# A change to a kernel

A Trainium2 kernel in raw Bass. Each change is traced through the code before it is run; then its result is given, and at the end why.

## The inputs

From the reference program:

~~~python
D_MODEL = 1024
BATCH = 1
SEQ = 2048
DEPTH = 2
GRID_W = 64
CTX_LEN = 256
D_MIX = 1024
FOUR_GROUPS = 4
FOUR_DIM = 64
D_FOUR = FOUR_GROUPS * FOUR_DIM
NA_HEADS = 6
NA_HEAD_DIM = 64
D_NA = NA_HEADS * NA_HEAD_DIM
NA_KH = 8
NA_KW = 16
GLA_HEADS = 4
GLA_DK = 48
GLA_DV = 96
D_GLA_K = GLA_HEADS * GLA_DK
D_GLA_V = GLA_HEADS * GLA_DV
GLA_RANK = 16
GLA_TAU = 16.0
GLA_CHUNK = 64
ROPE_BASE = 10000.0
EPS = 1e-6
IN_SIZES = (D_FOUR, D_FOUR, D_NA, D_NA, D_NA, D_NA, D_GLA_K, D_GLA_K, D_GLA_V, D_GLA_V, GLA_RANK, GLA_RANK)
D_IN = sum(IN_SIZES)
IN_SPLITS = tuple(int(s) for s in np.cumsum(IN_SIZES)[:-1])
_first_inputs = first_inputs
_narrow_inputs = first_inputs
DEPTH_2 = 1
N_HEADS = 8
HEAD_DIM = 64
ATTN_WIDTH = N_HEADS * HEAD_DIM
DILATIONS = ((128, 1), (512, 4), (2048, 16))
BLK = 128
ROPE_THETA = 10000.0
GMLP_GROUPS = 4
GMLP_WIDTH = D_MODEL // 2
GMLP_GROUP_DIM = GMLP_WIDTH // GMLP_GROUPS
CHUNK = 128
IN_COLS = 4 * ATTN_WIDTH + 3 * GMLP_WIDTH
def setup_inputs(seed=0):
    out = dict(first_inputs(seed))
    for name, value in second_inputs(seed + 1).items():
        if name != "x":
            out[name + "_2"] = value
    return out
def setup_inputs(seed=0):
    import zlib
    import numpy as np
    out = dict(_drawn_inputs(seed))
    spreads = {}
    factors = {'ctx': 3.016,
     'q_norm_2': 8.0,
     'k_norm_2': 8.0,
     'ln_v_g_2': 5.587,
     'ln_v_b_2': 6.109,
     'b_spatial_2': 2.918,
     'g_ple_2': 2.861,
     'b_ple_gate_2': 2.991}
    for name, (base, spread) in spreads.items():
        noise = np.random.default_rng([zlib.crc32(name.encode()), seed]).standard_normal(out[name].shape)
        drawn = base * np.exp(spread * noise) if base else spread * noise
        out[name] = __import__('jax').numpy.asarray(drawn.astype(out[name].dtype))
    for name, factor in factors.items():
        out[name] = (out[name] * factor).astype(out[name].dtype)
    return out
~~~

## The kernel

This version passes the check below. Parts that the changes do not touch are left out, as marked.

~~~python
import math
import numpy as np
import concourse.bass as bass
from concourse import mybir
from contextlib import contextmanager
F32 = mybir.dt.float32
F32R = mybir.dt.float32r
I32 = mybir.dt.int32
ALU = mybir.AluOpType
ACT = mybir.ActivationFunctionType
AX = mybir.AxisListType
D = 1024
KC = D // 128
LX, LC = 2048, 256
LT = LX + LC
NT = LT // 128
NX = LX // 128
DEPTH = 2
EPS = 1e-6
D_FOUR, D_NA, D_GK, D_GV = 256, 384, 192, 384
# ... lines 21 to 24 left out
GH, GDK, GDV, RANK, CH = 4, 48, 96, 16, 64
NCH = LT // CH
CM = 12
TM = 1024 + D_NA + D_GV
# ... lines 29 to 35 left out
class Phase:
    def __init__(self, nc, name):
        self.nc, self.name = nc, name
    def sb(self, name, shape, dt=F32):
        return self.nc.alloc_sbuf_tensor(f"{self.name}_{name}", list(shape), dt)
    def ps(self, name, shape=(128, 512)):
        return self.nc.alloc_psum_tensor(f"{self.name}_{name}", list(shape), F32)
    def sem(self, name):
        return self.nc.alloc_semaphore(f"{self.name}_{name}")
class Split:
    def __init__(self, alloc, name, shape):
        self.hi, self.lo = alloc(f"{name}_hi", shape, F32R), alloc(f"{name}_lo", shape, F32R)
# ... lines 48 to 55 left out
def phase(nc, name):
    with nc.cleanup_on_exit():
        yield Phase(nc, name)
def bcast_rows(row_ap, n, parts=128):
    return row_ap.rearrange("(a n) -> a n", a=1).to_broadcast([parts, n])
class FirstTokens:
    def __init__(self, P, nc, area, src, eps):
        self.nc, self.eps = nc, eps
        self.xb = [x.rearrange("p (t d) -> p t d", t=2) for x in (area[:, 0:2 * D], area[:, 2 * D:4 * D])]
        self.ss = P.sb("ss", [128, 2, 4])
        self.x_in = [P.sem(f"x_in{j}") for j in range(3)]
        self.ss_ok, self.xn_ok = P.sem("ss_ok"), P.sem("xn_ok")
        self.src = src
    def load(self, sp, h):
        g, t = h // 2, 4 * (h // 2 % 4) + 2 * (h % 2)
        sp.dma_start(self.xb[h % 3], self.src(g).rearrange("(t p) d -> p t d", p=128)[:, t:t + 2, :]).then_inc(self.x_in[h % 3], 16)
    def squares(self, act, h, out):
# ... lines 73 to 76 left out
        act.activation(self.ss[:, h % 2, 2:4], self.ss[:, h % 2, 0:2], ACT.Sqrt, scale=1.0 / D, bias=self.eps[:, 0:1]).then_inc(self.ss_ok, 1)
# ... lines 78 to 85 left out
def ada_phase(nc, io, keep, tokens):
    with phase(nc, "ada") as P:
# ... lines 88 to 96 left out
        c_in, b_in, c_ok, rows_ok, cols_ok, mm_ok = [P.sem(s) for s in ("c_in", "b_in", "c_ok", "rows_ok", "cols_ok", "mm_ok")]
        wv = io["w_ada"].rearrange("l (k p) n -> l k p n", p=128)
        with nc.Block() as block:
            @block.sync
            def _(sp):
                sp.dma_start(cs[:, :, :], io["cT"]).then_inc(c_in, 16)
# ... lines 103 to 106 left out
                for r in range(2):
                    sp.dma_start(brow[r:r + 1, :], io["b_ada"][0:1, 0:2 * D]).then_inc(b_in, 16)
                sp.dma_start(nw[:, :], io["norm_wT"][0:1, :, :].rearrange("a p k -> p (a k)")).then_inc(b_in, 16)
            @block.scalar
            def _(act):
                act.wait_ge(c_in, 16)
# ... lines 113 to 130 left out
            def _(dve):
# ... lines 132 to 134 left out
                dve.wait_ge(b_in, 48)
# ... lines 136 to 146 left out
def rank_rows(io):
    flat = io["branch"].rearrange("a t c -> (a t c)")
    return flat[4 * 128 * LT:4 * 128 * LT + 2 * RANK * LT].rearrange("(d r t) -> d r t", d=2, t=LT)
def decay_sums(io, hh, d):
    flat = io["branch"].rearrange("a t c -> (a t c)")
    return flat[0:4 * 128 * LT].rearrange("(x p t) -> x p t", p=128, t=LT)[2 * hh + d, :, :]
class Rotation:
    def __init__(self, P, nc, io, tables, chunks):
        self.nc, self.io, self.chunks = nc, io, chunks
        self.cs, self.sn = tables[:, 0:LX], tables[:, LX:2 * LX]
        self.perm = P.sb("perm", [128, 128])
        (self.perm_in, self.table_in, self.rot_mm, self.rot_ok) = [P.sem(n) for n in (
            "perm_in", "table_in", "rot_mm", "rot_ok")]
        self.rank_out = [P.sem(f"rank_out{j}") for j in range(2)]
    def plan(self, blocks, bank):
        self.bank = bank
        self.at = {n: r for r, n in enumerate(n for n, (c, a, b) in enumerate(blocks) if c in self.chunks and a < LX)}
        self.rank = {n: r for r, n in enumerate(n for n, (c, a, b) in enumerate(blocks) if c == self.chunks[0])}
    def load(self, sp):
        sp.dma_start(self.perm[:, :], self.io["rope_perm"]).then_inc(self.perm_in, 16)
        for x, t in enumerate((self.cs, self.sn)):
            sp.dma_start(t, self.io["rope_cs"][:, x, :]).then_inc(self.table_in, 16)
    def store_ranks(self, sp, n, a, b, z):
        r = self.rank[n]
        for d in range(2):
            sp.dma_start(rank_rows(self.io)[d, :, a:b], z[64 * d + GDK:64 * d + GDK + RANK, 0:b - a]).then_inc(self.rank_out[r % 2], 16)
    def turn(self, pe, n, z):
        r = self.at[n]
# ... lines 175 to 178 left out
        self.nc.tensor.matmul(self.bank[r % 2][:, :], self.perm[:, :], z[:, :], start=True, stop=True).then_inc(self.rot_mm, 1)
    def dve(self, dve, n, a, z):
        nc, r = self.nc, self.at[n]
        t = self.bank[r % 2]
# ... lines 183 to 188 left out
        nc.vector.tensor_tensor(t[:, :], t[:, :], self.sn[:, a:a + 512], ALU.mult)
        dve.drain()
        nc.vector.tensor_tensor(z[:, :], z[:, :], t[:, :], ALU.add).then_inc(self.rot_ok, 1)
# ... lines 192 to 198 stand in the diff
        self.acc = area[:, 1536:2560].rearrange("p (s n) -> p s n", s=2)
        self.ones = P.sb("mones", [128, 1])
        self.pick = P.sb("mpick", [128, 2, 2])
        self.brow = area[0:2, 2560:3072]
        self.grow = area[0:2, 3072:3584]
        self.bt = area[64:64 + 2 * KC, 2560:2560 + 128]
        self.bc = P.sb("mbc", [128, 2 * KC])
        self.nw = P.sb("mnw", [128, KC])
        self.sums = P.ps("msums", (128, 1024))
        self.cols, self.rows = self.sums[:, 0:512], self.sums[:, 512:1024]
        self.w_in = [P.sem(f"mw_in{j}") for j in range(3)]
        (self.w_used, self.one_ok, self.b_in, self.col_in, self.acc_ok, self.red_mm, self.row_ok, self.g_out) = [P.sem(n) for n in (
            "mw_used", "mone_ok", "mb_in", "mcol_in", "macc_ok", "mred_mm", "mrow_ok", "mg_out")]
    def pool(self, pool):
        io, D2 = self.io, 2 * D
# ... lines 214 to 216 left out
        for j, (l, c0) in enumerate(self.chunks):
            if j < self.NG:
                if j >= 1:
                    pool.wait_ge(self.row_ok, j)
                    pool.dma_start(gate_rows(io, self.chunks[j - 1][0])[:, self.chunks[j - 1][1] - D2:self.chunks[j - 1][1] - D2 + 512],
                                   self.grow[:, :]).then_inc(self.g_out, 16)
                for r in range(2):
                    pool.dma_start(self.brow[r:r + 1, :], io["b_ada"][l:l + 1, c0:c0 + 512]).then_inc(self.b_in, 16)
# ... lines 225 to 229 left out
            if j == self.NG:
                pool.wait_ge(self.row_ok, self.NG)
                pool.dma_start(gate_rows(io, 1)[:, 512:D], self.grow[:, :]).then_inc(self.g_out, 16)
        pool.wait_ge(self.g_out, 16 * self.NG)
# ... lines 234 to 260 left out
    def step(self, dve, j, k):
        nc, i = self.nc, KC * j + k
        if k == 0 and j >= 1:
            dve.wait_ge(self.red_mm, j)
        dve.wait_ge(self.w_in[i % 3], 16 * (i // 3 + 1))
        for s in range(2):
            if k == 0:
                last = nc.vector.tensor_scalar(self.acc[:, s, :], self.w[i % 3][:, :], self.keep["cs"][:, k, s:s + 1], None, ALU.mult)
            else:
                last = nc.vector.scalar_tensor_tensor(self.acc[:, s, :], self.w[i % 3][:, :], self.keep["cs"][:, k, s:s + 1],
                                                      self.acc[:, s, :], ALU.mult, ALU.add)
        last.then_inc(self.w_used, 1)
        if k == KC - 1:
            dve.drain().then_inc(self.acc_ok, 1)
        else:
            dve.drain()
    def row(self, dve, j):
        dve.wait_ge(self.red_mm, j + 1)
        dve.wait_ge(self.b_in, 32 * (j + 1))
        if j >= 1:
            dve.wait_ge(self.g_out, 16 * j)
        self.nc.vector.tensor_tensor(self.grow[:, :], self.rows[0:2, :], self.brow[:, :], ALU.add).then_inc(self.row_ok, 1)
    def reduced(self, n):
        j, p = (n - self.start) // self.period - 1, (n - self.start) % self.period
# ... lines 285 to 295 stand in the diff
        nc.vector.tensor_copy(bc[:, :], self.cols[:, 4 * KC:6 * KC])
        dve.drain()
        for s in range(2):
# ... lines 299 to 303 left out
def norm_transpose(P, nc, src, hT, ident, eps, groups, scale_of, shift_of, ahead=None, normed=False):
# ... lines 305 to 309 left out
    tp = [P.ps(f"ntp{b}") for b in range(4)]
# ... lines 311 to 319 left out
    with nc.Block() as block:
# ... lines 321 to 346 left out
        def _(act):
            for g, n in enumerate(groups):
# ... lines 349 to 355 left out
                act.activation(ss[:, g % 2, 4:4 + n], ss[:, g % 2, 0:n], ACT.Sqrt,
                               scale=1.0 / D, bias=eps[:, 0:1]).then_inc(ss_ok, 1)
# ... lines 358 to 412 left out
def norm_project_cm(P, nc, tokens, hT, ident, scale_of, shift_of, normed, ahead, w, dst, ends, area, rotation, mod=None):
# ... lines 414 to 434 left out
    with nc.Block() as block:
        @block.sync
        def _(sp):
# ... lines 438 to 441 left out
            def load(c):
                if c >= 2:
                    sp.wait_ge(w_ok, c - 1)
                sp.dma_start(raw[c % 2][:, :, :], w(c)).then_inc(w_in[c % 2], 16)
# ... lines 446 to 452 left out
            def store(n):
                c, a, b = blocks[n]
                if n in rotation.at:
                    sp.wait_ge(rotation.rot_ok, rotation.at[n] + 1)
# ... lines 457 to 459 left out
            for n, (c, a, b) in enumerate(blocks):
# ... lines 461 to 466 left out
                elif n == first[c] and c + 1 == NC:
                    sp.wait_ge(rotation.rot_ok, len(rotation.at))
# ... lines 469 to 596 left out
        def _(act):
            def evac(h):
                for kk in (1, 3):
# ... lines 600 to 602 left out
                    for j in range(2):
                        k = 2 * kk + j
                        act.activation(tm[1 + kk // 2][:, j, :], tp[1][:, 256 * j:256 * (j + 1)], ACT.Identity, scale=scale_of(k, h // 2), bias=shift_of(k, h // 2))
                    act.drain().then_inc(tp_act, 1)
                    act.activation(hT.hi[:, 2 * kk:2 * kk + 2, cols(h)], tm[1 + kk // 2], ACT.Copy).then_inc(hi_act, 1)
                    if kk == 1 and not normed and 1 <= h < NH - 1:
                        tokens.squares(act, h + 1, mod.sums)
# ... lines 610 to 619 left out
class FirstChunk:
    def __init__(self, P, src, width):
        self.raw = P.sb("traw", [128, KC, 512])
        self.w_in = P.sem("tw_in")
        self.src, self.width = src, width
    def load(self, sp):
        sp.dma_start(self.raw[:, :, 0:self.width], self.src).then_inc(self.w_in, 16)
# ... lines 627 to 675 stand in the diff
        act.activation(s, s, ACT.Exp, scale=-1.0)
        act.drain()
        act.activation(s, s, ACT.Ln, bias=1.0).then_inc(self.ln_ok, 1)
    def dve(self, dve, u):
        hh, d, a, w = self.place(u)
# ... lines 681 to 690 left out
def project_tm(P, nc, hT, first, w, dst, widths, funcs, tiles, heads=None, spatial=None, decays=None):
    n_chunks, width = len(funcs), max(widths)
    at = [sum(tiles[:c]) for c in range(n_chunks + 1)]
# ... lines 694 to 696 left out
    acc = [P.ps(f"tacc{b}") for b in range(3)]
# ... lines 698 to 700 left out
    units = {n: u for u, n in enumerate(at[c] + t for c in range(n_chunks) if funcs[c] is None for t in range(tiles[c]))}
    mm_ok, ev = [P.sem(s) for s in ("tmm_ok", "tev")]
    with nc.Block() as block:
        @block.sync
        def _(sp):
# ... lines 706 to 710 left out
            def load(c):
                sp.wait_ge(lo_dve, KC // 2 * c)
                sp.wait_ge(lo_pool, KC // 2 * c)
                sp.dma_start(raw[:, :, 0:widths[c]], w(c)).then_inc(w_in, 16)
# ... lines 715 to 734 left out
        def _(pe):
            for c in range(n_chunks):
                for t in range(tiles[c]):
# ... lines 738 to 748 left out
                    pe.drain().then_inc(mm_ok, 1) if t == tiles[c] - 1 else last.then_inc(mm_ok, 1)
# ... lines 750 to 808 left out
class Neighbourhood:
    def __init__(self, P, last):
        self.last = last
        self.q = P.sb("q", [128, 3, LX if last else LT])
        self.kk = P.sb("k", [128, 3, LT])
        self.t2 = P.sb("t2", [128, NA_H, 15, GRID])
        self.ti = P.sb("ti", [128, NA_H, 9 * GRID + LC])
        self.cmask = P.sb("cmask", [128, GRID])
        self.pad = P.sb("pad", [90, 128])
        self.q_in, self.k_in, self.pad_ok, self.pad_in, self.pad_out, self.t_in, self.z_ok = [P.sem(s) for s in (
            "q_in", "k_in", "pad_ok", "pad_in", "pad_out", "t_in", "tz_ok")]
# ... lines 820 to 825 left out
    def load_tokens(self, eng, io):
        eng.dma_start(self.q[:, :, :], io["zcm"][2:5, :, 0:LX if self.last else LT].rearrange("c p t -> p c t")).then_inc(self.q_in, 16)
        eng.dma_start(self.kk[:, :, :], io["zcm"][5:8, :, :].rearrange("c p t -> p c t")).then_inc(self.k_in, 16)
# ... lines 829 to 839 left out
    def scale(self, nc, pool):
        pool.wait_ge(self.z_ok, 1)
        pool.wait_ge(self.q_in, 16)
        for c in range(3):
            nc.gpsimd.tensor_scalar(self.q[:, c, :], self.q[:, c, :], NA_D ** -0.5, None, ALU.mult)
    def bias(self, nc, dve):
# ... lines 846 to 857 left out
def fourier_phase(nc, l, io, keep, na):
    with phase(nc, f"four{l}") as P:
# ... lines 860 to 880 left out
        with nc.Block() as block:
            @block.sync
            def _(sp):
                sp.dma_start(dch[:, :, :, :], io["dft_ch"]).then_inc(w_in, 16)
                sp.dma_start(wf[:, :, :], io["w_four"][l:l + 1, :, :, :].rearrange("a p k n -> p (a k) n")).then_inc(w_in, 16)
                sp.dma_start(fx[:, :, 0:LF], io["zcm"][0:2, :, 0:LF].rearrange("c p t -> p c t")).then_inc(fx_in, 16)
# ... lines 887 to 962 left out
            def _(dve):
# ... lines 964 to 969 left out
                na.bias(nc, dve)
# ... lines 971 to 976 left out
            def _(act):
                for t in range(1, NAB, 2):
                    act.wait_ge(ab_mm, t + 1)
                    act.activation(ab[:, t, :], acc[3][:, :], ACT.Copy).then_inc(ab_act, 1)
                for t in range(N2):
                    act.wait_ge(y_mm, t + 1)
# ... lines 983 to 989 stand in the diff
        s_sb = [P.sb(f"s{j}", [128, 832]) for j in range(3)]
        pt = [P.sb(f"pt{j}", [128, 2, 7, 128]) for j in range(2)]
# ... lines 992 to 994 left out
        o = [P.sb(f"o{j}", [128, D_NA]) for j in range(2)]
        sp_ps = [P.ps(f"sp{j}", (128, 1024)) for j in range(2)]
        tpa, tpb = P.ps("tpa"), P.ps("tpb")
        ops, otp = P.ps("ops"), P.ps("otp")
        (v_in, s_mm, m_ok, e_ok, ta_mm, tb_mm, ta_ev, tb_ev, pv_mm, ot_ev, back_mm, pz_ok, o_ev) = [P.sem(s) for s in (
            "v_in", "s_mm", "m_ok", "e_ok", "ta_mm", "tb_mm", "ta_ev", "tb_ev", "pv_mm", "ot_ev", "back_mm", "pz_ok", "o_ev")]
        o_out = [P.sem(f"o_out{j}") for j in range(2)]
        tiles = []
        for i in range(ROWS // 2):
            w0 = min(max(2 * i - 4, 0), ROWS - KH)
            inner = 2 <= i < ROWS // 2 - 2
            tiles.append((128 * i, w0, 9 if inner else 8, w0 - 2 * i + 7, inner))
        for i in range(0 if na.last else LC // 128):
            tiles.append((LX + 128 * i, 0, 0, 0, False))
        units = [(i, h) for i in range(len(tiles)) for h in range(NA_H)]
# ... lines 1010 to 1012 left out
        def key_tiles(i):
            _, w0, nr, _, _ = tiles[i]
# ... lines 1015 to 1020 left out
        with nc.Block() as block:
            @block.sync
# ... lines 1023 to 1028 stand in the diff
                    sp.wait_ge(o_out[j], 16 * (len(tiles) // 2))
            @block.tensor
            def _(pe):
                def score_pair(p):
                    i, c = units[2 * p][0], units[2 * p][1] // 2
                    tok, w0, nr, _, _ = tiles[i]
# ... lines 1035 to 1038 left out
                    for a, b, k0 in spans:
                        for h in range(2):
                            last = nc.tensor.matmul(sp_ps[h][:, a:b], q[64 * h:64 * h + 64, c, tok:tok + 128],
                                                    kk[64 * h:64 * h + 64, c, k0:k0 + b - a], start=True, stop=True)
# ... lines 1043 to 1078 left out
                pe.wait_ge(na.k_in, 16)
                score_pair(0)
                for p in range(NP + 2):
# ... lines 1082 to 1087 left out
                    if p == 1:
                        pe.wait_ge(v_in, 16)
# ... lines 1090 to 1095 left out
            def _(dve):
                def softmax_max(n):
# ... lines 1098 to 1103 left out
                    ps, ss, m = sp_ps[h % 2], s_sb[n % 3], st[:, i % 2, h, :]
# ... lines 1105 to 1108 left out
                    if nr:
                        bias = t2[:, h, b0:b0 + nr, :].rearrange("p r c -> p (r c)")
# ... lines 1111 to 1147 left out
            def _(act):
                def exps(n):
                    i, h = units[n]
                    w = tiles[i][2] * GRID + 256
# ... lines 1152 to 1155 left out
                    act.activation(s_sb[n % 3][:, 0:w], s_sb[n % 3][:, 0:w], ACT.Exp, scale=-1.0, bias=m[:, 1:2],
# ... lines 1157 to 1163 left out
                for n in range(NU):
# ... lines 1165 to 1171 left out
                    ks = key_tiles(units[n][0])
                    last = act.activation(pt[n // 2 % 2][:, n % 2, 4:6, :], tpb[:, 0:256].rearrange("p (a b) -> p a b", b=128), ACT.Copy)
                    if ks[-1][2] == 64:
# ... lines 1175 to 1181 stand in the diff
    fwd = list(range(LX // CH, NCH)) + list(range(LX // CH))
    order = [fwd, list(range(NCH - 1, LX // CH - 1, -1)) + list(range(LX // CH - 1, -1, -1))]
    KG = (NT + 3) // 4
    with phase(nc, f"gla{l}") as P:
# ... lines 1186 to 1193 stand in the diff
        ke = [kd[1], [P.sb(f"ke{d}", [128, LT]) for d in range(2)]]
        eb = P.sb("eb", [128, 2, 2, NCH])
        S = P.sb("S", [128, 2, NCH, GDV])
        at = P.sb("at", [128, 2, 2, CH])
        asum = [P.sb(f"asum{j}", [128, 2, 128]) for j in range(2)]
        o = [P.sb(f"o{j}", [128, 2 * GDV]) for j in range(2)]
        bank = [P.ps(f"bank{n}") for n in range(8)]
        aps = [[bank[2 * j + h] for h in range(2)] for j in range(2)]
        ops = [bank[4], bank[5]]
        ups = [[bank[b] for b in pair] for pair in ((6, 7), (0, 1), (2, 3), (4, 5), (6, 7), (6, 7), (6, 7))]
        back_bank = lambda hh, j: bank[6 + j % 2 if hh else 4 + j % 4]
        UB = 5
        batches = [range(s0, min(s0 + UB, NCH - 1)) for s0 in range(0, NCH - 1, UB)]
        NB = len(batches)
        NS = NCH - 1
        tiles = [n for j in range(NX // 2) for n in (NX // 2 - 1 - j, NX // 2 + j)]
# ... lines 1210 to 1237 stand in the diff
                        sp.wait_ge(m["o_ok"], NO)
                        wo.load(sp, l, io)
                    sp.wait_ge(m["o_ok"], g + 1)
# ... lines 1241 to 1245 left out
            def _(pe):
# ... lines 1247 to 1255 left out
                            last = nc.tensor.transpose(back_bank(hh, j)[:, (t - 4 * g) * 128:(t - 4 * g + 1) * 128],
                                                       ke[hh][d][:, t * 128:(t + 1) * 128], keep["ident"][:, :])
                        last.then_inc(m["kt_mm"], 1)
# ... lines 1259 to 1265 stand in the diff
                        pe.wait_ge(m["o_ok"], NO)
                    if i == 4:
                        pe.wait_ge(m["s_ok"], NS * hh + batches[0][-1] + 1)
                    elif i > 4:
                        pe.wait_ge(m["s_ok"], NS * hh + batches[i - 1][-1] + 1)
                    for s in batches[i]:
                        for d in range(2):
                            c = order[d][s]
                            p0 = 64 * (c % 2)
                            for h in range(2):
                                last = nc.tensor.matmul(ups[i][c % 2][64 * h:64 * h + 64, (s - batches[i][0]) * GDV:(s - batches[i][0] + 1) * GDV],
                                                        kt[d][p0:p0 + 64, c // 2, 64 * h:64 * h + 64],
                                                        v[p0:p0 + 64, c // 2, (2 * hh + h) * GDV:(2 * hh + h + 1) * GDV], start=True, stop=True)
                    last.then_inc(m["u_mm"], 1)
                def products(g):
                    hh, n = g // NO, tiles[g % NO]
# ... lines 1282 to 1285 left out
                    for d in range(2):
                        for x in range(2):
                            for h in range(2):
                                cc = h ^ x
                                c = 2 * n + cc
                                last = nc.tensor.matmul(aps[g % 2][h][64 * cc:64 * cc + 64, d * CH:(d + 1) * CH],
                                                        kd[hh][d][64 * h:64 * h + 64, c * CH:(c + 1) * CH],
                                                        qd[hh][d][64 * h:64 * h + 64, c * CH:(c + 1) * CH], start=True, stop=True)
                    last.then_inc(m["a_mm"], 1)
                def outputs(g):
# ... lines 1296 to 1304 left out
                    for d in range(2):
                        for x in range(2):
                            for h in range(2):
                                cc = h ^ x
# ... lines 1309 to 1332 left out
            def _(dve):
                def keys_decayed(hh, d):
                    dve.wait_ge(m["exp_k"], 2 * hh + d + 1)
                    dve.wait_ge(k_in[hh], 16)
# ... lines 1337 to 1342 left out
                def queries_decayed(hh, d):
                    dve.wait_ge(m["exp_q"], 2 * hh + d + 1)
                    dve.wait_ge(q_in[hh], 16)
                    nc.vector.tensor_tensor(qd[hh][d][:, 0:LQ], q[hh][:, 0:LQ], qd[hh][d][:, 0:LQ], ALU.mult).then_inc(m["qd_ok"], 1)
# ... lines 1347 to 1383 left out
                dve.wait_ge(m["cst_in"], 32)
# ... lines 1385 to 1394 left out
            def _(act):
                def exp_keys(hh, d):
                    act.wait_ge(b_in[hh][d], 16)
# ... lines 1398 to 1401 left out
                    act.activation(kd[hh][d][:, :], qd[hh][d][:, :], ACT.Exp, scale=-1.0 / 16).then_inc(m["exp_k"], 1)
                def exp_queries(hh, d):
                    act.drain()
                    act.activation(qd[hh][d][:, 0:LQ], qd[hh][d][:, 0:LQ], ACT.Exp, scale=1.0 / 16, bias=ls[:, 0:1]).then_inc(m["exp_q"], 1)
# ... lines 1406 to 1412 left out
                def values_out(g):
# ... lines 1414 to 1416 left out
                    for h in range(2):
                        last = act.activation(o[g % 2][:, h * GDV:(h + 1) * GDV], ops[h][:, 0:GDV], ACT.Copy)
# ... lines 1419 to 1429 left out
                for n in range(NO):
                    if n == 6:
                        keys_out(1, 0)
                    elif n == 8:
                        keys_out(1, 1)
# ... lines 1435 to 1443 stand in the diff
        for k in range(KC):
            sp.dma_start(self.raw[k], io["w_out"][l:l + 1, k * 128:(k + 1) * 128, :].rearrange("a p n -> p (a n)")).then_inc(self.raw_in[k], 16)
def normed_rows(io, t):
    return io["z2"][t * 128:(t + 1) * 128, D:2 * D] if t < NX else io["z2"][(t - NX) * 128:(t - NX + 1) * 128, 2 * D:3 * D]
def out_phase(nc, l, io, keep, wo):
    NO = NX if l == DEPTH - 1 else NT
# ... lines 1450 to 1454 left out
    with phase(nc, f"out{l}") as P:
        raw, raw_in = wo.raw, wo.raw_in
        w = Split(P.sb, "w", [128, KC, D])
        gate = P.sb("gate", [128, 2, D])
        gw = P.sb("gw", [128, GH, GDV])
# ... lines 1460 to 1464 left out
        sq = P.sb("sq", [128, GH, GDV])
        ss = P.sb("ss", [128, 2, 2, GH])
# ... lines 1467 to 1483 left out
        with nc.Block() as block:
            @block.sync
            def _(sp):
                for t in range(NO):
# ... lines 1488 to 1492 left out
                    sp.dma_start(gt[t % 2][:, :], io["ztm"][rows, 0:D]).then_inc(ld[t % 2], 16)
# ... lines 1494 to 1497 left out
                    if t == 0:
                        for h in range(GH):
                            sp.dma_start(gw[:, h, :], io["gla_norm_w"][l:l + 1, :].to_broadcast([128, GDV])).then_inc(gw_in, 16)
# ... lines 1501 to 1521 left out
            def _(dve):
                def mixed(t):
# ... lines 1524 to 1531 left out
                    if t == 0:
                        dve.wait_ge(gw_in, 16 * GH)
# ... lines 1534 to 1603 left out
            def _(act):
                def root(t):
                    act.wait_ge(ss_ok, t + 1)
                    act.activation(ss[:, t % 2, 1, :], ss[:, t % 2, 0, :], ACT.Sqrt, scale=1.0 / GDV, bias=keep["eps"][:, 0:1]).then_inc(sr_ok, 1)
                def rms(t):
# ... lines 1609 to 1613 left out
                    act.activation(ns[:, t % 2, 1:2], ns[:, t % 2, 0:1], ACT.Sqrt, scale=1.0 / D, bias=keep["eps"][:, 0:1]).then_inc(rms_ok, 1)
                def squared(t):
# ... lines 1616 to 1618 left out
                    act.activation(nb[:, t % 2, 1:2], nb[:, t % 2, 0:1], ACT.Sqrt, scale=1.0 / D, bias=keep["eps"][:, 0:1]).then_inc(sq_ok, 1)
                def scaled(t):
# ... lines 1621 to 1623 left out
                    act.activation(xn[t % 2][:, :], x[t % NXB][:, :], ACT.Identity, scale=nb[:, t % 2, 1:2]).then_inc(xn_ok, 1)
# ... lines 1625 to 1673 left out
class HeadNormRope:
    def __init__(self, P, nc, io, keep):
        self.nc, self.io, self.keep = nc, io, keep
        self.pos_i = P.sb("pos", [128, NX], I32)
        self.pos_f = P.sb("posf", [128, NX])
        self.inv = P.sb("inv", [128, 32])
        self.ang = P.sb("ang", [128, NX, 32])
        self.trn = P.sb("trn", [128, NX, 32])
        self.sc = P.sb("sc", [128, 2, NX, 32])
        self.wqk = P.sb("wqk", [128, 2, HD])
        self.x = [P.sb(f"x{j}", [128, HB, HD]) for j in range(2)]
        self.sq = [P.sb(f"sq{j}", [128, HB, HD]) for j in range(2)]
        self.pr = P.sb("pr", [128, 2, HB, 32])
        self.pp = P.sb("pp", [128, 2, HB, 32])
        self.ss = P.sb("ss", [128, 2, 2, HB])
        (self.cst_in, self.red_ok, self.sc_ok, self.sq_ok, self.ss_ok, self.sr_ok, self.n_ok, self.y_dve, self.y_pool,
         self.pp_ok) = [P.sem(s) for s in ("cst_in", "red_ok", "sc_ok", "sq_ok", "ss_ok", "sr_ok", "n_ok", "y_dve",
                                           "y_pool", "pp_ok")]
    def load(self, sp):
        io = self.io
        for dst, src in ((self.pos_i[:, :], io["positions"]), (self.inv[:, :], bcast_rows(io["inv_freq"], 32)),
                         (self.wqk[:, 0, :], bcast_rows(io["q_norm"], HD)), (self.wqk[:, 1, :], bcast_rows(io["k_norm"], HD))):
            sp.dma_start(dst, src).then_inc(self.cst_in, 16)
# ... lines 1697 to 1700 left out
    def tables_dve(self, dve):
# ... lines 1702 to 1709 left out
        dve.wait_ge(self.cst_in, 64)
# ... lines 1711 to 1737 left out
    def act(self, act, u, bank):
# ... lines 1739 to 1741 left out
        act.activation(self.sq[j][:, :, :].rearrange("p h d -> p (h d)"), bank[:, :], ACT.Square).then_inc(self.sq_ok, 1)
        act.wait_ge(self.ss_ok, u + 1)
        act.activation(self.ss[:, j, 1, :], self.ss[:, j, 0, :], ACT.Sqrt, scale=1.0 / HD,
                       bias=self.keep["eps"][:, 0:1]).then_inc(self.sr_ok, 1)
# ... lines 1746 to 1783 left out
class SpatialNorm:
    def __init__(self, P, nc, io, keep):
        self.nc, self.io, self.keep = nc, io, keep
        self.g, self.b = P.sb("lg", [128, 512]), P.sb("lb", [128, 512])
        self.bn = P.sb("bn", [128, 6])
        self.mv = P.sb("mv", [128, 2, 4])
        self.cst_in, self.sd_ok, self.sr_ok, self.v_ok = [P.sem(s) for s in ("ln_in", "sd_ok", "ln_sr", "v_ok")]
    def load(self, sp):
        sp.dma_start(self.g[:, :], bcast_rows(self.io["ln_v_g"], 512)).then_inc(self.cst_in, 16)
        sp.dma_start(self.b[:, :], bcast_rows(self.io["ln_v_b"], 512)).then_inc(self.cst_in, 16)
    def act(self, act, t):
        mv = self.mv[:, t % 2, :]
        act.wait_ge(self.sd_ok, t + 1)
        act.activation(mv[:, 2:3], mv[:, 1:2], ACT.Sqrt, bias=self.keep["eps"][:, 0:1]).then_inc(self.sr_ok, 1)
    def dve(self, dve, t, v, ev, n):
        vec, mv = self.nc.vector, self.mv[:, t % 2, :]
        dve.wait_ge(ev, n)
        if t == 0:
            dve.wait_ge(self.cst_in, 32)
# ... lines 1803 to 1816 left out
class FinalWeights:
    def __init__(self, P):
        self.wo = Split(P.sb, "wo", [128, KC, D])
        self.raw_in = [P.sem(f"raw_in{j}") for j in range(2)]
        self.hi_ok, self.lo_ok, self.plain_in = P.sem("hi_ok"), P.sem("lo_ok"), P.sem("plain_in")
    def load(self, sp, io, raw, k):
        if k >= 2:
            sp.wait_ge(self.lo_ok, k - 1)
        sp.dma_start(raw[k % 2][:, :], io["w_out2"][k * 128:(k + 1) * 128, :]).then_inc(self.raw_in[k % 2], 16)
# ... lines 1826 to 1832 left out
    def split(self, nc, pool, raw, k):
        pool.wait_ge(self.raw_in[k % 2], 16 * (k // 2 + 1))
        nc.gpsimd.tensor_copy(self.wo.hi[:, k, :], raw[k % 2][:, :]).then_inc(self.hi_ok, 1)
        pool.wait_ge(self.hi_ok, k + 1)
        nc.gpsimd.tensor_tensor(self.wo.lo[:, k, :], raw[k % 2][:, :], self.wo.hi[:, k, :].bitcast(F32), ALU.subtract).then_inc(self.lo_ok, 1)
def branch_phase(nc, io, keep, fw):
# ... lines 1839 to 1847 left out
    with phase(nc, "br") as P:
# ... lines 1849 to 1885 left out
        with nc.Block() as block:
# ... lines 1887 to 2033 left out
            def _(act):
# ... lines 2035 to 2042 left out
                def exps(s):
# ... lines 2044 to 2046 left out
                    for a in range(2):
                        for h in range(2):
                            c = 512 + 4 * (s % 2) + 2 * a + h
                            last = act.activation(s_sb[s % 2][:, a, h, c0:256], s_sb[s % 2][:, a, h, c0:256], ACT.Exp, scale=-1.0,
                                                  bias=o[n % 3][:, c:c + 1], accum_out=o[n % 3][:, c + 8:c + 9])
# ... lines 2052 to 2071 left out
def mixed_phase(nc, io, keep, fw):
    with phase(nc, "mo") as P:
        wo = fw.wo
# ... lines 2075 to 2087 left out
        (cst_in, wsT_mm, wsT_ok, ed_ok, ex_ok, sg_mm, sg_ev, mx_ok, t_mm, hi_act, t_ev, o_mm, h_ok, sq_ok) = [P.sem(n) for n in (
# ... lines 2089 to 2095 left out
        with nc.Block() as block:
            @block.sync
            def _(sp):
                def load(t):
                    if t >= 3:
                        sp.wait_ge(mx_ok, t - 2)
                    sp.dma_start(z[t % 3][:, :, :].rearrange("p a b -> p (a b)"), io["z2"][rows(t), 1536:WB]).then_inc(ldz[t % 3], 16)
                    sp.dma_start(ob[t % 3][:, :, :], io["branch"][:, rows(t), :].rearrange("b p c -> p b c")).then_inc(ldo[t % 3], 16)
                sp.dma_start(ws[:, :, :], io["w_spatial"].rearrange("g t s -> t g s")).then_inc(cst_in, 16)
                sp.dma_start(tril[:, :], io["tril"]).then_inc(cst_in, 16)
                sp.dma_start(bs[:, :], io["b_spatial"]).then_inc(cst_in, 16)
# ... lines 2107 to 2130 left out
            def _(pe):
# ... lines 2132 to 2155 left out
                pe.wait_ge(cst_in, 16 * NCST)
# ... lines 2157 to 2267 left out
def last_phase(nc, io, keep, fw):
    with phase(nc, "fin") as P:
# ... lines 2270 to 2283 left out
        (cst_in, rs_ok, r_ok, w_hi, w_dve, w_pool, hn_ok, t_mm, p_mm, hi_act, t_ev, g_mm, pl_mm, gb_ok, sg_ok, out_ok) = [P.sem(n) for n in (
# ... lines 2285 to 2291 left out
        with nc.Block() as block:
            @block.sync
            def _(sp):
                def load(t):
                    if t >= 4:
                        sp.wait_ge(out[t % 4], 16 * (t // 4))
                    sp.dma_start(h[t % 4][:, :], io["xres"][rows(t), :]).then_inc(ldh[t % 4], 16)
                    if t >= 2:
                        sp.wait_ge(p_mm, t - 1)
                    sp.dma_start(pl[t % 2][:, :], io["p2"][rows(t), :]).then_inc(ldp[t % 2], 16)
                sp.dma_start(gp[:, :], io["g_ple_T"]).then_inc(cst_in, 16)
                sp.dma_start(bg[:, :], bcast_rows(io["b_ple_gate"], D)).then_inc(cst_in, 16)
# ... lines 2304 to 2316 left out
            def _(pe):
# ... lines 2318 to 2330 left out
                for t in range(NX):
# ... lines 2332 to 2341 left out
                    last.then_inc(g_mm, 1)
# ... lines 2343 to 2352 left out
            def _(dve):
# ... lines 2354 to 2359 left out
                def take(t):
                    dve.wait_ge(p_mm, t + 1)
                    dve.wait_ge(t_mm, t + 1)
                    if t >= 2:
                        dve.wait_ge(g_mm, t - 1)
# ... lines 2365 to 2376 left out
                def gated(t):
                    dve.wait_ge(g_mm, t + 1)
# ... lines 2379 to 2393 left out
                dve.wait_ge(cst_in, 32)
# ... lines 2395 to 2410 left out
            def _(act):
                def take(t):
                    act.wait_ge(p_mm, t + 1)
                    if t >= 2:
                        act.wait_ge(g_mm, t - 1)
# ... lines 2416 to 2418 left out
                    if t == 0:
                        act.wait_ge(cst_in, 32)
# ... lines 2421 to 2427 left out
                act.activation(fw.ss[:, 1, :], fw.ss[:, 0, :], ACT.Sqrt, scale=1.0 / D, bias=keep["eps"][:, 0:1]).then_inc(rs_ok, 1)
# ... lines 2429 to 2436 left out
def second_block(nc, io, keep):
# ... lines 2438 to 2458 left out
    with phase(nc, "fw") as P:
        fw = FinalWeights(P)
        branch_phase(nc, io, keep, fw)
        with phase(nc, "fg") as G:
# ... lines 2463 to 2465 left out
def first_layer(nc, l, io, keep):
    last = l == DEPTH - 1
    xin = (lambda g: io["x"] if g < 4 else io["ctx"]) if l == 0 else (lambda g: io["z2"][0:LX, D:2 * D] if g < 4 else io["z2"][0:LC, 2 * D:3 * D])
    with phase(nc, f"tw{l}") as W:
# ... lines 2470 to 2474 left out
        with nc.cleanup_on_exit():
            hT = Split(nc.alloc_sbuf_tensor, f"hT_{l}", [128, KC, LT])
            with phase(nc, f"cm{l}") as P:
                order = [0, 1, 8, 9, 10, 11, 2, 3, 4, 5, 6, 7]
                ends = [LX if last and c in (0, 1, 2, 3, 4, 9) else LT for c in order]
                late = P.sb("area", [128, 3584])
                norm_project_cm(P, nc, tokens, hT, keep["ident"],
                                lambda k, g: keep["scale"][:, k, g // 4:g // 4 + 1],
                                lambda k, g: keep["shift"][:, k, g // 4:g // 4 + 1], l > 0, first.load,
                                lambda c: io["w_cm"][l * CM + order[c], :, :, :], lambda c, a, b: io["zcm"][order[c], :, a:b], ends, [area, late],
                                Rotation(P, nc, io, area, (2, 3, 4, 5)), None if last else Modulation(P, nc, io, keep, late))
            with phase(nc, f"tm{l}") as P:
                tiles = [NX if last else NT] * 2 + [NT] * 2
# ... lines 2488 to 2501 stand in the diff
        "eps": nc.alloc_sbuf_tensor("eps", [128, 1], F32),
        "cs": nc.alloc_sbuf_tensor("cs", [128, KC, 2], F32),
        "shift": nc.alloc_sbuf_tensor("shift", [128, KC, 2], F32),
        "scale": nc.alloc_sbuf_tensor("scale", [128, KC, 2], F32),
    }
    with phase(nc, "start") as P:
# ... lines 2508 to 2520 left out
def laid_out(a):
    f = lambda n: np.ascontiguousarray(a[n])
    sizes = (256, 256, 384, 384, 384, 384, 192, 192, 384, 384, 16, 16)
    at = np.cumsum((0,) + sizes)
    w = f("w_in")
    fx, fg, nq, nk, nv, ng, gq, gk, gv, gg, zf, zb = (w[:, :, at[i]:at[i + 1]] for i in range(12))
    def heads_padded(t, n=GH):
        out = np.zeros(t.shape[:-1] + (n, 64), t.dtype)
        out[..., :GDK] = t.reshape(t.shape[:-1] + (n, GDK))
# ... lines 2530 to 2533 left out
    def chunks(t, m):
        L = t.shape[0]
        return np.ascontiguousarray(t.reshape(L, KC, 128, -1, m).transpose(0, 3, 2, 1, 4).reshape(-1, 128, KC, m))
    wa = np.zeros((DEPTH, 64, 256), np.float32)
    wa[:, 0:RANK] = heads_padded(f("w_alpha_fwd"))
    wa[:, 32:32 + RANK] = heads_padded(f("w_alpha_bwd"))
    ba = np.stack([heads_padded(f("b_alpha_fwd")), heads_padded(f("b_alpha_bwd"))], 1)
    ba = ba.reshape(DEPTH, 4, 128).transpose(0, 2, 1)
# ... lines 2542 to 2611 left out
    io = {n: nc.dram_tensor(f"in_{n}", v.shape, mybir.dt.from_np(v.dtype), kind="ExternalInput").ap()
          for n, v in arrays.items()}
# ... lines 2614 to 2616 left out
        io[n] = nc.dram_tensor(f"scr_{n}", s, F32, kind="ExternalOutput" if n in debug else "Internal").ap()
# ... lines 2618 to 2627 left out
~~~

## The check

Each version is built for the chip and then run in the instruction-level simulator with its race detector on. The run must end, and the outputs must be finite and agree with the reference within bounds. A version can fail by a data race, a semaphore race, a deadlock, NaN or inf, wrong values, a read of memory that it has not written, or a refusal by the build. The simulator fills memory that was never written with NaN and refuses most reads of bytes that still belong to an earlier tile. The race detector takes semaphore waits and drains, with what follows from them, as order. Queue order serves between TensorE's matmuls and transposes, except in the row-tile case below; on another engine it does not order a compute instruction's write after an earlier compute instruction's read, whatever the distance. It also counts as data races, when nothing orders them, two engines on one PSUM bank and 32-partition quadrant, reads included; two matmuls from different row tiles of one tiling mode into one bank and quadrant; and two Pool instructions in which different Q7 cores both read or both write the same 16 partitions, the cores being counted from each operand's start partition. A wait on an engine's compute instruction covers its earlier compute instructions. Most reads of SBUF or PSUM bytes last written under another tensor's name are refused, padding included.

## Change 1, to the kernel above

~~~diff
--- before.py
+++ after.py
@@ -192,7 +192,7 @@
 class Modulation:
     def __init__(self, P, nc, io, keep, area):
         self.nc, self.io, self.keep = nc, io, keep
-        self.start, self.period = 9, 6
+        self.start, self.period = 26, 4
         self.chunks = [(0, 2 * D), (0, 2 * D + 512), (1, 2 * D), (1, 2 * D + 512)] + [(1, n * 512) for n in range(4)]
         self.NG = 4
         self.w = [area[:, j * 512:(j + 1) * 512] for j in range(3)]
@@ -285,11 +285,11 @@
         return j if p == 1 and 0 <= j < len(self.chunks) else None
     def dve(self, dve, n):
         j, p = (n - self.start) // self.period, (n - self.start) % self.period
-        if p == 2 and 1 <= j <= self.NG:
+        if p == 1 and 1 <= j <= self.NG:
             self.row(dve, j - 1)
-        if 0 <= j < len(self.chunks) and p >= 2:
-            self.step(dve, j, 2 * p - 4)
-            self.step(dve, j, 2 * p - 3)
+        if 0 <= j < len(self.chunks) and p >= 1:
+            for k in range(3 * p - 3, min(3 * p, KC)):
+                self.step(dve, j, k)
     def columns(self, dve):
         nc, bc = self.nc, self.bc
         dve.wait_ge(self.red_mm, len(self.chunks))
@@ -627,49 +627,53 @@
 class DecaySums:
     def __init__(self, P, nc, l, io, tiles):
         self.nc, self.l, self.io = nc, l, io
-        self.z, self.wa, self.ba = P.sb("dz", [64, 512]), P.sb("dwa", [64, 256]), P.sb("dba", [128, 4])
+        self.z, self.wa, self.ba = P.sb("dz", [128, 512]), P.sb("dwa", [128, 128]), P.sb("dba", [128, 4])
         self.start, self.g, self.s = P.sb("dstart", [128, 512]), P.sb("dg", [128, 512]), P.sb("ds", [128, 512])
-        self.bank = P.ps("dbank")
+        self.bank = [P.ps(f"dbank{j}") for j in range(4)]
         (self.c_in, self.z_in, self.g_mm, self.g_ev, self.ln_ok, self.b_ok, self.b_out) = [P.sem(n) for n in (
             "dc_in", "dz_in", "dg_mm", "dg_ev", "dln_ok", "db_ok", "db_out")]
-        self.at = {sum(tiles[:c]) + 3 * j: 5 * c + j for c in range(4) for j in range(5)}
+        self.at = {sum(tiles[:c]) + 3 * j + 1: 5 * c + j for c in range(4) for j in range(5)}
     def place(self, u):
         a = 512 * (u // 4)
         return u // 2 % 2, u % 2, a, min(512, LT - a)
     def ranks(self, sp, seg):
         a, w = 512 * seg, min(512, LT - 512 * seg)
         if seg:
-            sp.wait_ge(self.g_mm, 4 * seg)
-        for d in range(2):
-            sp.dma_start(self.z[32 * d:32 * d + RANK, 0:w], rank_rows(self.io)[d, :, a:a + w]).then_inc(self.z_in, 16)
+            sp.wait_ge(self.g_mm, seg)
+        for j in range(4):
+            sp.dma_start(self.z[32 * j:32 * j + RANK, 0:w], rank_rows(self.io)[j % 2, :, a:a + w]).then_inc(self.z_in, 16)
     def load(self, sp):
         l, io = self.l, self.io
-        sp.dma_start(self.wa[:, :], io["w_alpha"][l:l + 1, :, :].rearrange("a p n -> p (a n)")).then_inc(self.c_in, 16)
+        self.ranks(sp, 0)
+        for hh in range(2):
+            sp.dma_start(self.wa[64 * hh:64 * hh + 64, :], io["w_alpha"][l:l + 1, :, hh * 128:(hh + 1) * 128].rearrange("a p n -> p (a n)")).then_inc(self.c_in, 16)
         sp.dma_start(self.ba[:, :], io["b_alpha"][l:l + 1, :, :].rearrange("a p n -> p (a n)")).then_inc(self.c_in, 16)
         sp.dma_start(self.start[:, :], io["chunk_start"][:, 0:512]).then_inc(self.c_in, 16)
-        self.ranks(sp, 0)
     def store(self, sp, u):
         hh, d, a, w = self.place(u)
         sp.wait_ge(self.b_ok, u + 1)
         sp.dma_start(decay_sums(self.io, hh, d)[:, a:a + w], self.g[:, 0:w]).then_inc(self.b_out, 16)
-        if u % 4 == 3 and u < 19:
+        if u % 4 == 0 and u < 16:
             self.ranks(sp, u // 4 + 1)
     def pe(self, pe, u):
-        hh, d, a, w = self.place(u)
+        if u % 4:
+            return
         if u == 0:
-            pe.wait_ge(self.c_in, 48)
+            pe.wait_ge(self.c_in, 64)
         else:
             pe.wait_ge(self.g_ev, u)
-        pe.wait_ge(self.z_in, 32 * (u // 4 + 1))
-        self.nc.tensor.matmul(self.bank[:, 0:w], self.wa[32 * d:32 * d + RANK, hh * 128:(hh + 1) * 128],
-                              self.z[32 * d:32 * d + RANK, 0:w], start=True, stop=True).then_inc(self.g_mm, 1)
+        pe.wait_ge(self.z_in, 64 * (u // 4 + 1))
+        w = self.place(u)[3]
+        for j in range(4):
+            last = self.nc.tensor.matmul(self.bank[j][:, 0:w], self.wa[32 * j:32 * j + RANK, :], self.z[32 * j:32 * j + RANK, 0:w], start=True, stop=True)
+        last.then_inc(self.g_mm, 1)
     def act(self, act, u):
         hh, d, a, w = self.place(u)
         g, s = self.g[:, 0:w], self.s[:, 0:w]
-        act.wait_ge(self.g_mm, u + 1)
+        act.wait_ge(self.g_mm, u // 4 + 1)
         if u:
             act.wait_ge(self.b_out, 16 * u)
-        act.activation(g, self.bank[:, 0:w], ACT.Identity, bias=self.ba[:, 2 * d + hh:2 * d + hh + 1]).then_inc(self.g_ev, 1)
+        act.activation(g, self.bank[u % 4][:, 0:w], ACT.Identity, bias=self.ba[:, 2 * d + hh:2 * d + hh + 1]).then_inc(self.g_ev, 1)
         act.drain()
         act.activation(s, g, ACT.Abs)
         act.drain()
@@ -983,7 +987,7 @@
                     if t >= 4:
                         act.wait_ge(y_out[t % 4], 16 * (t // 4))
                     act.activation(yo[t % 4][:, :], acc[4 + t % 2][:, :], ACT.Copy).then_inc(y_ev, 1)
-def neighbourhood_phase(nc, l, io, keep, na):
+def neighbourhood_phase(nc, l, io, keep, na, pre):
     with phase(nc, f"na{l}") as P:
         q, kk, t2, ti = na.q, na.kk, na.t2, na.ti
         v = P.sb("v", [128, NT, D_NA])
@@ -1023,6 +1027,8 @@
             def _(sp):
                 sp.dma_start(v[:, :, :], io["ztm"][:, 1024:1024 + D_NA].rearrange("(t p) c -> p t c", p=128)).then_inc(v_in, 16)
                 for i, t in enumerate(tiles):
+                    if i == 2:
+                        pre.load(sp, io)
                     sp.wait_ge(o_ev, i + 1)
                     sp.dma_start(io["mix"][t[0]:t[0] + 128, 256:640], o[i % 2][:, :]).then_inc(o_out[i % 2], 16)
                 for j in range(2):
@@ -1175,7 +1181,7 @@
                         last = act.activation(pt[n // 2 % 2][0:64, n % 2, 6, :], tpb[0:64, 256:384], ACT.Copy)
                     last.then_inc(tb_ev, 1)
                 values_out(NP - 1)
-def gla_phase(nc, l, io, keep, wo):
+def gla_phase(nc, l, io, keep, wo, pre):
     last_layer = l == DEPTH - 1
     NO = NX if last_layer else NT
     LQ = LX if last_layer else LT
@@ -1186,8 +1192,9 @@
         mask = P.sb("mask", [128, 2, CH], I32)
         ls = P.sb("ls", [128, 1])
         q = [P.sb(f"q{j}", [128, LT]) for j in range(2)]
-        k = [P.sb(f"k{j}", [128, LT]) for j in range(2)]
-        v = P.sb("v", [128, NT, GH * GDV])
+        pre.place_rest(P)
+        k = [pre.k, P.sb("k1", [128, LT])]
+        v = pre.v
         qd = [wo.buf[0:2], [P.sb(f"qd1{d}", [128, LT]) for d in range(2)]]
         kd = [wo.buf[2:4], [P.sb(f"kd1{d}", [128, LT]) for d in range(2)]]
         kt = [P.sb(f"kt{d}", [128, NT, 128]) for d in range(2)]
@@ -1210,28 +1217,25 @@
         tiles = (list(range(NX, NT)) if NO == NT else []) + tiles
         def steps_needed(n):
             return max(order[0].index(2 * n + 1), order[1].index(2 * n))
-        names = ("cst_in", "v_in",
+        names = ("cst_in",
                  "ls_ok", "exp_q", "exp_k", "qd_ok", "kte_ok", "kt_mm", "kt_ev", "u_mm", "s_ok", "a_mm", "a_ok", "o_mm", "o_ok")
         m = {n: P.sem(n) for n in names}
-        b_in = [[P.sem(f"b{hh}{d}_in") for d in range(2)] for hh in range(2)]
-        q_in, k_in = [[P.sem(f"{n}{hh}_in") for hh in range(2)] for n in ("q", "k")]
+        b_in = [pre.sums_in, [P.sem(f"b1{d}_in") for d in range(2)]]
+        q_in, k_in = [P.sem(f"q{hh}_in") for hh in range(2)], [pre.keys_in, P.sem("k1_in")]
         o_out = [P.sem(f"o_out{j}") for j in range(2)]
         def group(g):
             return range(4 * g, min(4 * g + 4, NT))
         with nc.Block() as block:
             @block.sync
             def _(sp):
-                for hh in range(2):
-                    sp.dma_start(qd[hh][0][:, :], decay_sums(io, hh, 0)).then_inc(b_in[hh][0], 16)
-                    sp.dma_start(k[hh][:, :], io["zcm"][10 + hh, :, :]).then_inc(k_in[hh], 16)
-                    sp.dma_start(qd[hh][1][:, :], decay_sums(io, hh, 1)).then_inc(b_in[hh][1], 16)
-                    if hh == 0:
-                        sp.dma_start(v[:, :, :], io["ztm"][:, 1024 + D_NA:TM].rearrange("(t p) c -> p t c", p=128)).then_inc(m["v_in"], 16)
-                    sp.dma_start(q[hh][:, 0:LQ], io["zcm"][8 + hh, :, 0:LQ]).then_inc(q_in[hh], 16)
-                    if hh == 0:
-                        for cc in range(2):
-                            sp.dma_start(mask[64 * cc:64 * cc + 64, :, :],
-                                         io["gla_mask"][64 * cc:64 * cc + 64, :, 64 * cc:64 * cc + 64]).then_inc(m["cst_in"], 16)
+                sp.dma_start(q[0][:, 0:LQ], io["zcm"][8, :, 0:LQ]).then_inc(q_in[0], 16)
+                for cc in range(2):
+                    sp.dma_start(mask[64 * cc:64 * cc + 64, :, :],
+                                 io["gla_mask"][64 * cc:64 * cc + 64, :, 64 * cc:64 * cc + 64]).then_inc(m["cst_in"], 16)
+                sp.dma_start(qd[1][0][:, :], decay_sums(io, 1, 0)).then_inc(b_in[1][0], 16)
+                sp.dma_start(k[1][:, :], io["zcm"][11, :, :]).then_inc(k_in[1], 16)
+                sp.dma_start(qd[1][1][:, :], decay_sums(io, 1, 1)).then_inc(b_in[1][1], 16)
+                sp.dma_start(q[1][:, 0:LQ], io["zcm"][9, :, 0:LQ]).then_inc(q_in[1], 16)
                 for g in range(2 * NO):
                     hh, n = g // NO, tiles[g % NO]
                     if g == NO:
@@ -1259,7 +1263,7 @@
                 def states(hh, i):
                     if i == 0:
                         pe.wait_ge(m["kt_ev"], KG * 2 * (hh + 1))
-                        pe.wait_ge(m["v_in"], 16)
+                        pe.wait_ge(pre.values_in, 16)
                     if hh and i == 1:
                         pe.wait_ge(m["a_ok"], NO)
                     if hh and i == 3:
@@ -1435,9 +1439,27 @@
                     values_out(n)
                 for n in range(NO):
                     values_out(NO + n)
+class LinearInputs:
+    def __init__(self, P, nc):
+        self.sums_in = [P.sem(f"sums{d}_in") for d in range(2)]
+        self.keys_in, self.values_in = P.sem("keys_in"), P.sem("values_in")
+        self.nc = nc
+    def place(self, P):
+        right = lambda name, shape: self.nc.alloc_sbuf_tensor(f"{P.name}_{name}", shape, F32, side="right")
+        self.sums = [right(f"sums{d}", [128, LT]) for d in range(2)]
+        self.place_rest(P)
+    def place_rest(self, P):
+        right = lambda name, shape: self.nc.alloc_sbuf_tensor(f"{P.name}_{name}", shape, F32, side="right")
+        self.k, self.v = right("k0", [128, LT]), right("v", [128, NT, GH * GDV])
+    def load(self, sp, io):
+        sp.dma_start(self.sums[0][:, :], decay_sums(io, 0, 0)).then_inc(self.sums_in[0], 16)
+        sp.dma_start(self.k[:, :], io["zcm"][10, :, :]).then_inc(self.keys_in, 16)
+        sp.dma_start(self.sums[1][:, :], decay_sums(io, 0, 1)).then_inc(self.sums_in[1], 16)
+        sp.dma_start(self.v[:, :, :], io["ztm"][:, 1024 + D_NA:TM].rearrange("(t p) c -> p t c", p=128)).then_inc(self.values_in, 16)
 class OutputWeights:
     def __init__(self, P):
-        self.buf = [P.sb(f"buf{j}", [128, LT]) for j in range(4)]
+        self.buf = [P.nc.alloc_sbuf_tensor(f"{P.name}_buf{j}", [128, LT], F32, side="right") if j < 2 else P.sb(f"buf{j}", [128, LT])
+                    for j in range(4)]
         self.raw = [self.buf[k // 2][:, (k % 2) * D:(k % 2 + 1) * D] for k in range(KC)]
         self.raw_in = [P.sem(f"raw_in{k}") for k in range(KC)]
     def load(self, sp, l, io):
@@ -2488,14 +2510,17 @@
                 project_tm(P, nc, hT, first, lambda c: io["w_gate" if c < 2 else "w_val"][l * 2 + c % 2, :, :, :],
                            lambda c, t: io["ztm"][t * 128:(t + 1) * 128, (c * 512 if c < 2 else 256 + c * 384):(c * 512 + 512 if c < 2 else 640 + c * 384)],
                            [512, 512, 384, 384], [ACT.Silu] * 2 + [ACT.Copy] * 2, tiles, decays=DecaySums(P, nc, l, io, tiles))
-    with phase(nc, f"nain{l}") as P:
-        na = Neighbourhood(P, last)
-        fourier_phase(nc, l, io, keep, na)
-        neighbourhood_phase(nc, l, io, keep, na)
-    with phase(nc, f"wo{l}") as P:
-        wo = OutputWeights(P)
-        gla_phase(nc, l, io, keep, wo)
-        out_phase(nc, l, io, keep, wo)
+    with phase(nc, f"pre{l}") as Q:
+        pre = LinearInputs(Q, nc)
+        with phase(nc, f"nain{l}") as P:
+            na = Neighbourhood(P, last)
+            fourier_phase(nc, l, io, keep, na)
+            pre.place(P)
+            neighbourhood_phase(nc, l, io, keep, na, pre)
+        with phase(nc, f"wo{l}") as P:
+            wo = OutputWeights(P)
+            gla_phase(nc, l, io, keep, wo, pre)
+            out_phase(nc, l, io, keep, wo)
 def program(nc, io):
     keep = {
         "ident": nc.alloc_sbuf_tensor("ident", [128, 128], F32),
~~~

### Trace

1. Hunks in order.
 - `Modulation`: start 9→26, period 6→4. The row moves to p==1, with up to three steps per block.
 - `DecaySums`: `z` [128,512], `wa` [128,128], four PSUM banks, four row-tile matmuls per segment. New counts on `c_in`, `z_in`, `g_mm`; `at` shifted by 1.
 - `neighbourhood_phase`: `pre.load` on SP at i == 2.
 - `gla_phase`: `k[0]`, `v` and four semaphores come from `pre`; the hh = 0 loads of sums, k and v are removed.
 - `LinearInputs` is new, with right-side tensors. `OutputWeights` puts `buf0` and `buf1` on the right.
 - `first_layer`: a `pre` phase encloses both old phases.

2. Modulation, first trip. Does every step still run? n=27 has p=1 and takes k=0..2, n=28 takes 3..5, n=29 takes range(6, 8). That is eight steps in order, so i = KC*j+k is unbroken. `reduced` gives j=0 at n = 31. The last chunk, j=7, steps at n=55..57 and is reduced at n = 26+32+1 = 59. Twelve chunks of five blocks (2304 tokens in 512s) give n = 0..59, so `columns`' wait for red_mm 8 can be met, on the last block.

3. Modulation, same-block wait. At n=31 DVE runs `row(0)` and `step(1,0)`, both waiting for red_mm 1, which PE issues in the same block rather than one earlier. The accumulator was drained at n=29, so PE's input is ready. Whether PE reaches it without DVE work placed after `dve(31)` depends on left-out lines. For pool, `row(j-1)` still precedes `step(j,0)`, so row_ok j comes before the weights of chunk j are needed.

4. DecaySums layout. Does row tile j carry (hh,d) of unit u%4 = j? `wa` rows 64hh.. hold columns hh*128.. of the 64-row array, with forward at row 0 and backward at row 32. Row 32j is therefore hh=j//2, d=j%2. `place(u)` gives hh=u//2%2, d=u%2, and `z` row 32j takes rank row j%2. All three agree. Starts 0/32/64/96 with K=16 are legal. The size-1 merge in the rearrange has the form the old `w_alpha` load had, now with sliced columns; the axis of size 1 adds no step.

5. DecaySums PSUM. Matmuls of different row tiles in one bank would collide, but each writes its own `self.bank[j]`. Three `tacc` banks plus four make 7 of 8 among the printed allocations. At segment 1, PE waits g_ev 4, so ACT has read all four banks before the rewrite.

6. DecaySums counts. c_in: two `wa` loads, `ba` and `start` give 64, and PE waits 64. z_in: 64 per segment. `store(0)` issues `ranks(1)` behind g_mm 1. PE at u=4 waits z_in 128, and at u=16 it waits 320, met by `ranks(4)` at u=12. g_mm rises once per segment on the last matmul, and a wait on it covers the three earlier ones. ACT waits u//4+1: 1 for u=0..3 and 5 for u=16..19. In the last layer `at` has 13 as its highest offset in 16 tiles, so all 20 units stay. DVE's use of `start` follows ACT's ln_ok, which follows PE's wait for 64.

7. Space in the neighbourhood phase, per partition in bytes. `na`: q 27648, k 27648, t2 23040, ti 19968, cmask 256, pad 512, sum 99072. Phase: v 27648, s 9984, pt 14336, o 3072, sum 55040. New right side: sums 18432, k0 9216, v 27648, sum 55296. Together 209408; `keep` adds 512 + 4 + 3×64 = 708, giving 210116. The Trainium skill's page on SBUF leaves about 208 KiB, so about 2,700 remain for the left-out allocations (lines 992 to 994) and any other `keep` entries. `st` and similar are small as far as indices show, but this stays a possible refusal that cannot be closed.

8. Loads at i == 2. Source rows of `zcm`, `ztm` and the decay sums come from earlier phases, and nothing printed in this phase writes them. Each destination has its own semaphore at 16. They are issued behind the output of the second tile. The semaphores live in the `pre` phase, so gla's waits for 16 on `sums_in`, `keys_in` and `values_in` can pass.

9. Which tensors do those loads write? `pre.place(P)` runs with P = `nain{l}`, so names are `nain{l}_sums0`, `nain{l}_sums1`, `nain{l}_k0`, `nain{l}_v`. Leaving `with phase(nc, f"nain{l}")` runs `cleanup_on_exit`, freeing them.
 Then `OutputWeights(P)` allocates `wo{l}_buf0` and `wo{l}_buf1` on the right, and `pre.place_rest(P)` inside `gla{l}` allocates `gla{l}_k0` and `gla{l}_v`. Sizes and order match (9216, 9216, 9216, 27648), so the addresses should coincide: the design hands bytes over by address.

10. Who writes those bytes under the new names before the first read? The gla SP block now starts with `q[0]`, the mask, `qd[1][0]`, `k[1]` and so on. The old `qd[0][0]`, `k[0]`, `qd[0][1]` and `v` loads are gone. `qd[0]` is `wo.buf[0:2]`. In `exp_keys(0, 0)` ACT waits `b_in[0][0]` = `sums_in[0]` at 16, already met, and reads `qd[0][0][:, :]`, i.e. `wo0_buf0`. The last write of those bytes was the DMA under `nain0_sums0`. The check refuses most reads of bytes last written under another tensor's name. Nothing printed between rewrites them.

11. The other handed-over tensors meet the same rule. DVE's `keys_decayed` takes `k[0]` = `gla0_k0`, written as `nain0_k0`. PE's `states` reads `v` = `gla0_v`, written as `nain0_v`. Even if the addresses did not coincide, the new tensors would hold unwritten or other tensors' bytes.

12. Gla remainder. cst_in still gets 32 from two mask DMAs, and k_in, q_in, b_in for hh = 1 each get 16. No wait was orphaned by dropping `v_in`, since `states` now waits `pre.values_in`.

13. Weighing. The renamed-tensor read is certain on every schedule, in layer 0 at the first gla ACT read. The margin in step 7 would be met earlier, at build, but is only possible; the same-block wait in step 3 is less likely. The forecast is that the simulator refuses the read of `wo0_buf0`, bytes that still belong to `nain0_sums0`.

Verdict before the run: it reads memory that it has not written, or goes out of bounds (chance of passing: 7 in 100).

### Result

The version read memory that it had not written, or went out of bounds.

~~~text
RuntimeError: Attempt to read data for sbuf tensor wo0_buf0 (id: 90) accessed memory that's potentially conflicting with
  - nain0_sums0 (line 1448, 
~~~

## Trying a fix

Steps 9 to 11 found it: `wo0_buf0` (id 90) is the first gla read, `nain0_sums0` the last writer, allocated by the `right` lambda at line 1448; the message is cut there. The repair must read sums, `k0` and `v` through the tensors that the DMAs wrote, their bytes staying reserved.

~~~diff
--- before.py
+++ after.py
@@ -1196,5 +1196,5 @@
         k = [pre.k, P.sb("k1", [128, LT])]
         v = pre.v
-        qd = [wo.buf[0:2], [P.sb(f"qd1{d}", [128, LT]) for d in range(2)]]
+        qd = [pre.sums, [P.sb(f"qd1{d}", [128, LT]) for d in range(2)]]
         kd = [wo.buf[2:4], [P.sb(f"kd1{d}", [128, LT]) for d in range(2)]]
         kt = [P.sb(f"kt{d}", [128, NT, 128]) for d in range(2)]
@@ -1448,8 +1448,8 @@
         right = lambda name, shape: self.nc.alloc_sbuf_tensor(f"{P.name}_{name}", shape, F32, side="right")
         self.sums = [right(f"sums{d}", [128, LT]) for d in range(2)]
-        self.place_rest(P)
+        self.k, self.v = self.place_rest(P)
     def place_rest(self, P):
         right = lambda name, shape: self.nc.alloc_sbuf_tensor(f"{P.name}_{name}", shape, F32, side="right")
-        self.k, self.v = right("k0", [128, LT]), right("v", [128, NT, GH * GDV])
+        return right("k0", [128, LT]), right("v", [128, NT, GH * GDV])
     def load(self, sp, io):
         sp.dma_start(self.sums[0][:, :], decay_sums(io, 0, 0)).then_inc(self.sums_in[0], 16)
~~~

Gla now reads and overwrites `pre.sums`, `pre.k` and `pre.v` under their writing names. `buf0`, `buf1` and the second `place_rest` keep the same bytes reserved, and `wo.load` rewrites the buffers before the output phase reads `raw`. Space is unchanged and was accepted by the build. The risks are that a handle whose phase has ended is refused, or that a race in the DecaySums counts of layer 1 was hidden. Passing is somewhat likelier than not. Chance of passing: 66 in 100.

The patched version passed the check.

The run confirms that reads through the loading handles pass, those of freed `nain` tensors included; the patched version was not run on a chip. Bytes and order are likely as before, so the patch only quiets the check; it gives up no overlap. Two phrases overreach: "the first gla read" is the first refused one, and for "overwrites `pre.sums`, `pre.k` and `pre.v`" the printed lines write `pre.sums` alone.

## Why change 1 failed

The check's stated rule decides: most reads of bytes last written under another tensor's name are refused. Before the change, gla's own SP block loaded these tensors under the names it read.

On a chip the name means nothing. With equal sizes, order and side the addresses likely coincide, and the DMA waits stand, so likely only the checker objects. The allocator's code is not printed, and a chip run of the failing version is not run.

The trace in hindsight. Steps 9 and 10 decided it, and they hold. Step 7's sum holds too: 99072 + 55040 + 55296 + 708 = 210116, leaving about 2,700 of about 212,800. Its doubt is settled, because the failing version was built and run, and the patched version keeps the same allocations in that phase. Step 3's doubt, on PE's order around `red_mm`, rested on left-out lines; the patched version keeps that code and finishes. Step 6's remark on `start` also leaned on left-out DVE lines. Steps 9 and 10 inferred equal addresses from order and size; the message shows that the first pair overlaps, not that every pair coincides exactly. Step 11's k and v reads were likely not reached in the failing run. The refusal does not turn on step 10's "already met". Step 13's "first gla ACT read" rests on left-out ACT lines.

To carry over. When a prefetch is carried from one phase to the next by allocating a new tensor over the old bytes, list each read and check that its handle is the one through which those bytes were last written. A new handle may reserve the space, but under this check most reads of it are refused before it is written.
